# A change to a kernel

A Trainium2 kernel in Tile. Each change is traced through the code before it is run; then its result is given, and at the end why.

## The reference

~~~python
import jax, jax.numpy as jnp
from jax import lax
import numpy as np
D_MODEL = 1024
BATCH = 1
SEQ = 512
DEPTH = 1
N_HEADS = 8
HEAD_DIM = 64
W_ATTN = N_HEADS * HEAD_DIM
C_CONF = D_MODEL // 2
CONF_WIDTH = 31
C_SC = D_MODEL // 2
SC_WIDTH = 3
N_BRANCH = 3
D_FF = ((8 * D_MODEL + 2) // 3 + 255) // 256 * 256
BLOCK_Q = 128
EPS = 1e-6
SPLIT_SIZES = (W_ATTN, W_ATTN, W_ATTN, C_CONF, C_CONF, C_SC, C_SC, C_SC, N_BRANCH * D_MODEL)
SPLIT_IDX = tuple(int(i) for i in np.cumsum(SPLIT_SIZES)[:-1])
N_IN = int(sum(SPLIT_SIZES))
kernel_name = "hybrid_stickbreak_conformer_shortconv_gated"
def rms_norm(x, g):
    xf = x.astype(jnp.float32)
    y = xf * lax.rsqrt(jnp.mean(xf * xf, axis=-1, keepdims=True) + EPS)
    return (y * g.astype(jnp.float32)).astype(x.dtype)
def layer_norm(x, g, b):
    xf = x.astype(jnp.float32)
    mu = jnp.mean(xf, axis=-1, keepdims=True)
    var = jnp.mean(jnp.square(xf - mu), axis=-1, keepdims=True)
    y = (xf - mu) * lax.rsqrt(var + EPS)
    return (y * g.astype(jnp.float32) + b.astype(jnp.float32)).astype(x.dtype)
def causal_depthwise_conv(x, w):
    width, ch = w.shape
    return lax.conv_general_dilated(
        x, w[:, None, :].astype(x.dtype), window_strides=(1,), padding=[(width - 1, 0)],
        dimension_numbers=("NWC", "WIO", "NWC"), feature_group_count=ch)
def stick_breaking_attention(q, k, v):
    b, h, s, dh = q.shape
    nb = s // BLOCK_Q
    scale = float(1.0 / np.sqrt(dh))
    qb = q.reshape(b, h, nb, BLOCK_Q, dh).transpose(2, 0, 1, 3, 4)
    kpos = jnp.arange(s)
    def one_block(args):
        qi, bi = args
        z = jnp.einsum("bhqd,bhkd->bhqk", qi, k, preferred_element_type=jnp.float32) * scale
        qpos = bi * BLOCK_Q + jnp.arange(BLOCK_Q)
        causal = kpos[None, :] < qpos[:, None]
        log_1m_beta = jnp.where(causal, -jax.nn.softplus(z), 0.0)
        rest = lax.cumsum(log_1m_beta, axis=log_1m_beta.ndim - 1, reverse=True) - log_1m_beta
        attn = jnp.where(causal, jnp.exp(jax.nn.log_sigmoid(z) + rest), 0.0)
        return jnp.einsum("bhqk,bhkd->bhqd", attn.astype(v.dtype), v)
    out = lax.map(one_block, (qb, jnp.arange(nb)))
    return out.transpose(1, 2, 0, 3, 4).reshape(b, h, s, dh)
def setup_inputs(seed: int = 0) -> dict:
    key = jax.random.key(seed)
    ks = jax.random.split(key, 20)
    f32 = jnp.float32
    def nrm(k, shape, fan_in):
        return jax.random.normal(k, shape, f32) * (fan_in ** -0.5)
    def gain(k, shape):
        return 1.0 + 0.05 * jax.random.normal(k, shape, f32)
    def small(k, shape):
        return 0.02 * jax.random.normal(k, shape, f32)
    L = DEPTH
    return {
        "x": jax.random.normal(ks[0], (BATCH, SEQ, D_MODEL), f32),
        "mix_norm_g": gain(ks[1], (L, D_MODEL)),
        "w_in": nrm(ks[2], (L, D_MODEL, N_IN), D_MODEL),
        "q_norm_g": gain(ks[3], (L, HEAD_DIM)),
        "k_norm_g": gain(ks[4], (L, HEAD_DIM)),
        "w_attn_out": nrm(ks[5], (L, W_ATTN, D_MODEL), W_ATTN),
        "conf_dw_w": nrm(ks[6], (L, CONF_WIDTH, C_CONF), CONF_WIDTH),
        "conf_dw_b": small(ks[7], (L, C_CONF)),
        "conf_ln_g": gain(ks[8], (L, C_CONF)),
        "conf_ln_b": small(ks[9], (L, C_CONF)),
        "w_conf_out": nrm(ks[10], (L, C_CONF, D_MODEL), C_CONF),
        "sc_conv_w": nrm(ks[11], (L, SC_WIDTH, C_SC), SC_WIDTH),
        "w_sc_out": nrm(ks[12], (L, C_SC, D_MODEL), C_SC),
        "gate_b": small(ks[13], (L, N_BRANCH, D_MODEL)),
        "w_o": nrm(ks[14], (L, D_MODEL, D_MODEL), D_MODEL),
        "ffn_norm_g": gain(ks[15], (L, D_MODEL)),
        "w_ffn_in": nrm(ks[16], (L, D_MODEL, 2 * D_FF), D_MODEL),
        "w_ffn_out": nrm(ks[17], (L, D_FF, D_MODEL), D_FF),
    }
def reference(x, mix_norm_g, w_in, q_norm_g, k_norm_g, w_attn_out, conf_dw_w, conf_dw_b,
              conf_ln_g, conf_ln_b, w_conf_out, sc_conv_w, w_sc_out, gate_b, w_o,
              ffn_norm_g, w_ffn_in, w_ffn_out):
    b, s, _ = x.shape
    for l in range(DEPTH):
        u = rms_norm(x, mix_norm_g[l])
        proj = u @ w_in[l]
        q, k, v, cf_val, cf_gate, sc_x, sc_bg, sc_cg, gates = jnp.split(proj, SPLIT_IDX, axis=-1)
        q = rms_norm(q.reshape(b, s, N_HEADS, HEAD_DIM), q_norm_g[l]).transpose(0, 2, 1, 3)
        k = rms_norm(k.reshape(b, s, N_HEADS, HEAD_DIM), k_norm_g[l]).transpose(0, 2, 1, 3)
        v = v.reshape(b, s, N_HEADS, HEAD_DIM).transpose(0, 2, 1, 3)
        o = stick_breaking_attention(q, k, v).transpose(0, 2, 1, 3).reshape(b, s, W_ATTN)
        y_a = o @ w_attn_out[l]
        hb = cf_val * jax.nn.sigmoid(cf_gate)
        hb = causal_depthwise_conv(hb, conf_dw_w[l]) + conf_dw_b[l]
        hb = jax.nn.silu(layer_norm(hb, conf_ln_g[l], conf_ln_b[l]))
        y_b = hb @ w_conf_out[l]
        hc = sc_bg * causal_depthwise_conv(sc_cg * sc_x, sc_conv_w[l])
        y_c = hc @ w_sc_out[l]
        g = jax.nn.sigmoid(gates.reshape(b, s, N_BRANCH, D_MODEL) + gate_b[l])
        merged = g[:, :, 0] * y_a + g[:, :, 1] * y_b + g[:, :, 2] * y_c
        x = x + merged @ w_o[l]
        hf = rms_norm(x, ffn_norm_g[l]) @ w_ffn_in[l]
        gt, up = jnp.split(hf, 2, axis=-1)
        x = x + (jax.nn.silu(gt) * up) @ w_ffn_out[l]
    return x
_drawn_inputs = setup_inputs
def setup_inputs(seed=0):
    import zlib
    import numpy as np
    out = dict(_drawn_inputs(seed))
    spreads = {}
    factors = {'q_norm_g': 6.522,
     'k_norm_g': 8.0,
     'conf_dw_b': 4.864,
     'conf_ln_g': 3.39,
     'conf_ln_b': 8.0,
     'gate_b': 8.0}
    for name, (base, spread) in spreads.items():
        noise = np.random.default_rng([zlib.crc32(name.encode()), seed]).standard_normal(out[name].shape)
        drawn = base * np.exp(spread * noise) if base else spread * noise
        out[name] = __import__('jax').numpy.asarray(drawn.astype(out[name].dtype))
    for name, factor in factors.items():
        out[name] = (out[name] * factor).astype(out[name].dtype)
    return out
~~~

## The kernel

This version passes the check below.

~~~python
from contextlib import ExitStack
import concourse.bass as bass
import concourse.tile as tile
from concourse import mybir
from concourse._compat import with_exitstack
from concourse.masks import make_identity
F32 = mybir.dt.float32
F32R = mybir.dt.float32r
AF = mybir.ActivationFunctionType
ALU = mybir.AluOpType
PSUM = bass.MemoryType.PSUM
P = 128
S = 512
D = 1024
KT = D // P
NT = S // P
NH = 8
DFF = 2816
EPS = 1e-6
CW = 31
SCW = 3
BIG = 1e30
CONV_AT = (0, 25, 27, 27)
LAG = 8
PRIO = 2000
TICKS = (3, 4)
CT = 4
POOLW = (2, 3)
C_CONF = CT * P
@with_exitstack
def hybrid_layer(ctx, tc, x, mix_norm_g, w_in, q_norm_g, k_norm_g, w_attn_out, conf_dw_w,
                 conf_dw_b, conf_ln_g, conf_ln_b, w_conf_out, sc_conv_w, w_sc_out, gate_b,
                 w_o, ffn_norm_g, w_ffn_in, w_ffn_out, out):
    nc = tc.nc
    x, w_in, w_o = x[0], w_in[0], w_o[0]
    w_attn_out, w_conf_out, w_sc_out = w_attn_out[0], w_conf_out[0], w_sc_out[0]
    w_ffn_in, w_ffn_out, out = w_ffn_in[0], w_ffn_out[0], out[0]
    pool = lambda name, **kw: ctx.enter_context(tc.tile_pool(name=name, **kw))
    ops = pool("ops", bufs=1)
    ops.tile([P, 32], F32, name="pad")
    sb = pool("sb", bufs=1)
    odd = pool("odd", bufs=1)
    cst = pool("cst", bufs=1)
    ps = pool("ps", bufs=1, space=PSUM)
    BUFS = {"raw": 3, "wh": 3, "wl": 3, "u": 16, "m": 18, "b": 8, "v": 2, "cf": 5, "c": 4, "t": 6,
            "s": 2, "a": 4, "l0": 2, "r": 2, "l1": 1, "l2": 1, "mm": 4, "z": 3, "o": 1}
    count = [0]
    def alloc(tag, shape=(P, S), dt=F32):
        count[0] += 1
        where = ps if tag in ("mm", "z", "o") else odd if tag in ("c", "cf") else sb
        return where.tile(list(shape), dt, tag=tag, name=f"{tag}_{count[0]}", bufs=BUFS[tag])
    def psum(tag="mm"):
        return alloc(tag)
    def tmp(dt=F32, shape=(P, S)):
        return alloc("t", shape, dt)
    def table(ins):
        tc.stamp_issue_order_token(ins.ins, "table")
    def exp_log():
        table(nc.scalar.preload_act_table_set("natural_log_exp_and_others"))
    def act(o, i, f, **kw):
        table(nc.scalar.activation(o, i, f, **kw))
    def split_to(hi, lo, src, copy=None, sub=None):
        (copy or nc.scalar.copy)(hi, src)
        (sub or nc.vector.tensor_sub)(lo, src, hi.bitcast(F32))
    def split(src, tag):
        hi, lo = alloc(tag, dt=F32R), alloc(tag, dt=F32R)
        split_to(hi, lo, src)
        return hi, lo
    def mm(o, lhsT, rhs, start, stop):
        nc.tensor.matmul(o, lhsT, rhs, start=start, stop=stop, skip_group_check=True)
    def mm3(o, a, b, start, stop):
        mm(o, a[0], b[0], start, False)
        mm(o, a[0], b[1], False, False)
        mm(o, a[1], b[0], False, stop)
    queue, later = [], []
    def defer(steps, fn):
        later.append([steps, fn])
    def tick(n=1):
        while n and (queue or later):
            if queue:
                try:
                    took = next(queue[0])
                except StopIteration:
                    queue.pop(0)
                    continue
            n -= 1
            for item in list(later):
                item[0] -= 1
                if item[0] <= 0 or not queue:
                    later.remove(item)
                    item[1]()
    def drain():
        while queue or later:
            tick()
    def call(fn):
        fn()
        return
        yield
    def raw(src, kt, width):
        with tc.high_priority():
            t = alloc("raw", (P, kt, width))
            nc.sync.dma_start(t, src.rearrange("(k p) n -> p k n", p=P))
        return t
    nsplit = [0]
    def wsplit(src):
        nsplit[0] += 1
        kt, n = src.shape[1], src.shape[2]
        with tc.high_priority():
            hi, lo = alloc("wh", (P, kt, n), F32R), alloc("wl", (P, kt, n), F32R)
            split_to(hi, lo, src, sub=nc.gpsimd.tensor_sub if nsplit[0] in POOLW else None)
        return hi, lo
    def unit(src, j, a, done):
        src, a = src(), a()
        w = wsplit(src[:, :, j * P:(j + 1) * P])
        kt = src.shape[1]
        o = psum()
        for k in range(kt):
            mm3(o, (w[0][:, k, :], w[1][:, k, :]), a[k], k == 0, k == kt - 1)
            if k == kt - 1:
                done(o)
            yield
    def once(fn):
        box = []
        def get():
            if not box:
                box.append(fn())
            return box[0]
        return get
    def in_raw(col, w=None):
        return once(lambda: raw((w_in if w is None else w)[:, col:col + 2 * P], KT, 2 * P))
    ctx.enter_context(tc.manual_schedule(engines={mybir.EngineType.PE}))
    def load_x(tag):
        t = []
        for i in range(NT):
            t.append([alloc(tag) for _ in range(2)])
            for n in range(2):
                nc.sync.dma_start(t[i][n], x[i * P:(i + 1) * P, n * S:(n + 1) * S])
        return t
    def xblock(t, i, f):
        return t[i][f // 4][:, f % 4 * P:(f % 4 + 1) * P]
    with tc.high_priority(offset=1000000):
        xt = load_x("m")
    rows_w = alloc("s", (P, P))
    rows = alloc("s", (P, P))
    rows_g = ops.tile([KT, P], F32, name="rows_g")
    nc.scalar.dma_start(rows_g, mix_norm_g[0].rearrange("(k p) -> k p", p=P))
    at = {}
    r = 0
    for name, src, n in (("dw_b", conf_dw_b[0], CT),
                         ("ln_g", conf_ln_g[0], CT), ("ln_b", conf_ln_b[0], CT),
                         ("sc_w", sc_conv_w[0].rearrange("t c -> (t c)"), SCW * CT),
                         ("gate_b", gate_b[0].rearrange("t c -> (t c)"), 3 * KT),
                         ("ffn_g", ffn_norm_g[0], KT)):
        nc.sync.dma_start(rows[r:r + n, :], src.rearrange("(k p) -> k p", p=P))
        at[name] = r
        r += n
    for name, src in (("q_g", q_norm_g), ("k_g", k_norm_g)):
        for h in range(2):
            nc.sync.dma_start(rows[r:r + 1, h * 64:(h + 1) * 64], src)
        at[name] = r
        r += 1
    nr = r
    nw = CW * CT
    nc.sync.dma_start(rows_w[:nw, :], conf_dw_w[0].rearrange("t (c p) -> (t c) p", p=P))
    ident_f = alloc("c", (P, P))
    make_identity(nc, ident_f)
    identr = ops.tile([P, P], F32R, name="identr")
    nc.gpsimd.tensor_copy(identr, ident_f)
    ident = identr.bitcast(F32)
    big_ident = ops.tile([P, P], F32R, name="big_ident")
    nc.gpsimd.tensor_scalar_mul(big_ident, ident_f, BIG)
    eps = cst.tile([P, 1], F32, name="eps")
    nc.gpsimd.memset(eps, EPS)
    cols = cst.tile([P, nr], F32, name="cols")
    cols_w = cst.tile([P, nw], F32, name="cols_w")
    cols_g = cst.tile([P, KT], F32, name="cols_g")
    def transpose_rows(dst, src, n):
        pt = psum("o")
        nc.tensor.transpose(pt[:, :n], src[:n, :], ident[:n, :n])
        nc.vector.tensor_copy(dst, pt[:, :n])
    def col(name, i=0):
        return cols[:, at[name] + i:at[name] + i + 1]
    def const(name, fill, n=1):
        t = ops.tile([P, n * P], F32R, name=name)
        f = tmp(shape=(P, P))
        fill(f)
        for i in range(n):
            nc.gpsimd.tensor_copy(t[:, i * P:(i + 1) * P], f)
        return t
    def filled(v):
        return lambda f: nc.gpsimd.memset(f, v)
    def below(v):
        def fill(f):
            nc.gpsimd.memset(f, v)
            nc.gpsimd.affine_select(f, f, [[-1, P]], ALU.is_ge, 0.0, base=0, channel_multiplier=1)
        return fill
    def heads(f):
        nc.gpsimd.memset(f, 0.0)
        for h in range(2):
            nc.gpsimd.memset(f[h * 64:(h + 1) * 64, h * 64:(h + 1) * 64], 1.0 / 64)
    def rsqrt(y, m, w):
        t, s = w
        act(t, m, AF.Ln, bias=eps)
        act(y, t, AF.Exp, scale=-0.5)
        nc.scalar.activation(s, y, AF.Square)
        nc.vector.scalar_tensor_tensor(t, m, eps, s, ALU.add, ALU.mult)
        nc.vector.tensor_scalar(t, t, -0.5, 1.5, ALU.mult, ALU.add)
        nc.vector.tensor_mul(y, y, t)
    exp_log()
    transpose_rows(cols_g, rows_g, KT)
    uT = [(alloc("u", dt=F32R), alloc("u", dt=F32R)) for _ in range(KT)]
    pts = [psum(tag) for tag in ["mm"] * 4 + ["z"] * 3 + ["o"]]
    with tc.high_priority(offset=1000000):
        for t in range(NT):
            st = cst.tile([P, 4], F32, name=f"st{t}")
            for n in range(2):
                junk = tmp()
                nc.scalar.activation(junk, xt[t][n], AF.Square, accum_out=st[:, n:n + 1],
                                     scale=1.0 / 32)
            nc.vector.tensor_add(st[:, 0:1], st[:, 0:1], st[:, 1:2])
            rsqrt(st[:, 1:2], st[:, 0:1], (st[:, 2:3], st[:, 3:4]))
            for n in range(2):
                nc.vector.tensor_scalar_mul(xt[t][n], xt[t][n], st[:, 1:2])
            for f in range(KT):
                nc.tensor.transpose(pts[f][:, t * P:(t + 1) * P], xblock(xt, t, f), ident)
        for f in range(KT):
            hi, lo = uT[f]
            g = cols_g[:, f:f + 1]
            nc.scalar.activation(hi, pts[f], AF.Copy, scale=g)
            nc.vector.scalar_tensor_tensor(lo, pts[f], g, hi.bitcast(F32), ALU.mult, ALU.subtract)
    U = lambda: uT
    neg_tri2 = const("neg_tri2", below(-1.0), 2)
    neg_tri = neg_tri2[:, :P]
    neg_ones = const("neg_ones", filled(-1.0))
    head_mean = const("head_mean", heads)
    cf = []
    marks = []
    def cf_gate(p):
        t = alloc("cf", (P, CW - 1 + S))
        nc.gpsimd.memset(t[:, :CW - 1], 0.0)
        act(t[:, CW - 1:], p, AF.Sigmoid)
        cf.append(t)
    def cf_val(i):
        def done(p):
            marks.append(nc.vector.tensor_mul(cf[i][:, CW - 1:], p, cf[i][:, CW - 1:]))
        return done
    cfg, cfv = [[in_raw(c + i * P) for i in (0, 2)] for c in (2048, 1536)]
    gates = [unit(cfg[i // 2], i % 2, U, cf_gate) for i in range(CT)]
    vals = [unit(cfv[i // 2], i % 2, U, cf_val(i)) for i in range(CT)]
    queue += gates[:2] + vals[:2] + gates[2:]
    tick(1)
    tick(19)
    transpose_rows(cols, rows, nr)
    q_g8 = cst.tile([P, 1], F32, name="q_g8")
    nc.vector.tensor_scalar_mul(q_g8, col("q_g"), 0.125)
    transpose_rows(cols_w, rows_w, nw)
    drain()
    own, other = [(0, 64), (64, 128)], [(64, 128), (0, 64)]
    pairs = [[[], []] for _ in range(NH // 2)]
    def head_norm(g, done):
        def start(p):
            q, sq, sh, sl = tmp(), tmp(), tmp(F32R), tmp(F32R)
            with tc.high_priority(offset=PRIO):
                nc.scalar.activation(sq, p, AF.Square)
                split_to(sh, sl, sq, nc.vector.tensor_copy)
            nc.scalar.activation(q, p, AF.Copy, scale=g)
            def mean():
                m = psum()
                mm(m, head_mean, sh, True, False)
                mm(m, head_mean, sl, False, True)
                y = tmp()
                with tc.high_priority(offset=PRIO):
                    rsqrt(y, m, (sq, tmp()))
                    nc.vector.tensor_mul(y, q, y)
                done(y)
            defer(LAG, mean)
        return start
    def queries(p):
        def done(q):
            for e in range(2):
                a, b = own[e], other[e]
                t1, t2 = alloc("m", dt=F32R), alloc("m", dt=F32R)
                src = q[a[0]:a[1], :]
                hi = t1[a[0]:a[1], :]
                nc.scalar.copy(hi, src)
                nc.scalar.copy(t1[b[0]:b[1], :], src)
                nc.vector.tensor_sub(t2[a[0]:a[1], :], src, hi.bitcast(F32))
                nc.vector.tensor_sub(t2[b[0]:b[1], :], src, hi.bitcast(F32))
                pairs[p][e] += [t1, t2]
        return head_norm(q_g8, done)
    def keys(p):
        def done(kk):
            for e in range(2):
                a, b = own[e], other[e]
                t1 = alloc("m", dt=F32R)
                src = kk[a[0]:a[1], :]
                hi = t1[a[0]:a[1], :]
                nc.scalar.copy(hi, src)
                nc.vector.tensor_sub(t1[b[0]:b[1], :], src, hi.bitcast(F32))
                pairs[p][e].append(t1)
        return head_norm(col("k_g"), done)
    vT = []
    def values():
        o = [psum(tag) for tag in ("z", "z", "z", "o")]
        for kk in range(0, KT, 4):
            t = raw(w_in[kk * P:(kk + 4) * P, 1024:1536], 4, S)
            for k2 in range(0, 4, 2):
                w = wsplit(t[:, k2:k2 + 2, :])
                for k1 in range(2):
                    k = kk + k2 + k1
                    for i in range(NT):
                        a = [u[:, i * P:(i + 1) * P] for u in uT[k]]
                        mm3(o[i], a, (w[0][:, k1, :], w[1][:, k1, :]), k == 0, k == KT - 1)
                        if k == KT - 1:
                            if not vT:
                                vT.extend(alloc("v", (P, 2, NH, 2, 64), F32R) for _ in range(2))
                            hv = vT[i // 2][:, i % 2]
                            split_to(hv[:, :, 0, :], hv[:, :, 1, :],
                                     o[i].rearrange("p (h d) -> p h d", h=NH))
                        yield
    GROUPS = ((3, 2), (1,), (0,))
    def attend(h, oT):
        e, pr = h % 2, h // 2
        q1, q2, k2 = pairs[pr][e]
        L = {}
        po = []
        st = {}
        def spans(g):
            c = 0
            for k in GROUPS[g]:
                yield k, slice(c, c + S - k * P), k * P
                c += S - k * P
        def scores(g):
            z = psum("z")
            n = sum(S - k * P for k in GROUPS[g])
            ks = [k2[:, c:c + P] for _, _, c in spans(g)]
            (_, w, c), *rest = spans(g)
            mm(z[:, w], ks[0], q1[:, c:], True, False)
            mm(z[:, :len(ks) * P], big_ident, neg_tri2[:, :len(ks) * P], False, False)
            mm(z[:, w], ks[0], q2[:, c:], False, not rest)
            for i, (_, w, c) in enumerate(rest):
                mm(z[:, w], ks[i + 1], q1[:, c:], False, False)
                mm(z[:, w], ks[i + 1], q2[:, c:], False, True)
            t = alloc("s")[:, :n]
            z = z[:, :n]
            nc.scalar.activation(t, z, AF.Abs)
            act(t, t, AF.Exp, scale=-1.0)
            act(t, t, AF.Ln, bias=1.0)
            marks.append(nc.vector.scalar_tensor_tensor(t, z, 0.0, t, ALU.max, ALU.add))
            l = alloc(f"l{g}", (P, 2, n + P * (g == 0)), F32R)
            split_to(l[:, 0, :n], l[:, 1, :n], t, nc.vector.tensor_copy)
            L[g] = l[:, :, :n]
            if g == 0:
                r = alloc("r", (P, P))
                nc.gpsimd.tensor_add(r, t[:, :P], t[:, 2 * P:])
                split_to(l[:, 0, n:], l[:, 1, n:], r, nc.gpsimd.tensor_copy, nc.gpsimd.tensor_sub)
                blocks = l.rearrange("p i (a b) -> p i a b", b=P)
                L["last"], L["23"] = l[:, :, :P], blocks[:, :, 1::2, :]
            st[g] = z, t
        def weights(g):
            z, t = st[g]
            n = t.shape[1]
            for w, src in {0: [(slice(2 * P, n), "last")], 1: [(slice(P, n), "23")],
                           2: [(slice(P, n), 1), (slice(2 * P, n), "23")]}[g]:
                for part in range(2):
                    mm(z[:, w], neg_ones, L[src][:, part], False, False)
            for part in range(2):
                mm(z, neg_tri, L[g][:, part], False, part == 1)
            act(t, z, AF.Exp)
            ah, al = alloc("a", dt=F32R)[:, :n], alloc("a", dt=F32R)[:, :n]
            split_to(ah, al, t)
            st[g] = ah, al
        def mix(g):
            if g == 0:
                po.append(psum("o"))
            ah, al = st[g]
            for k, w, c in spans(g):
                hl = vT[k // 2][:, k % 2, h].rearrange("p i d -> p (i d)")
                mm(po[0][:, c:], hl, ah[:, w], k == NT - 1, False)
                mm(po[0][:, c:], hl, al[:, w], False, k == 0)
            if g == len(GROUPS) - 1:
                a, b = 64 * e, 64 * e + 64
                o = tmp()
                nc.scalar.copy(o[0:64, :], po[0][64:128, :])
                nc.vector.tensor_add(o[a:b, :], po[0][0:64, :], o[0:64, :])
                split_to(oT[0][a:b, :], oT[1][a:b, :], o[a:b, :])
        return scores, weights, mix
    hc = []
    def conv(y, pad, width, w, b):
        if b is None:
            nc.scalar.activation(y, pad[:, :S], AF.Copy, scale=w(0))
        else:
            nc.scalar.activation(y, pad[:, :S], AF.Identity, scale=w(0), bias=b)
        for n in range(1, width):
            nc.vector.scalar_tensor_tensor(y, pad[:, n:n + S], w(n), y, ALU.mult, ALU.add)
        return y
    def short_conv(i):
        cg, ys = {}, {}
        def gate(j):
            def done(p):
                cg[j] = alloc("c")
                nc.scalar.copy(cg[j], p)
            return done
        def value(j):
            def done(p):
                pad = alloc("c", (P, SCW - 1 + S))
                nc.gpsimd.memset(pad[:, :SCW - 1], 0.0)
                nc.vector.tensor_mul(pad[:, SCW - 1:], p, cg[j])
                ys[j] = conv(alloc("c"), pad, SCW, lambda n: col("sc_w", n * CT + i + j), None)
            return done
        def last(j):
            def done(p):
                nc.vector.tensor_mul(ys[j], p, ys[j])
                hc.append(split(ys[j], "m"))
            return done
        for c, f in ((3584, gate), (2560, value), (3072, last)):
            t = in_raw(c + i * P)
            for j in range(2):
                yield unit(t, j, U, f(j))
    exp_log()
    merged = {}
    mT = []
    def branch(g, w, a, last=False):
        for f4 in range(0, KT, 4):
            wy = once(lambda f4=f4: raw(w[:, f4 * P:(f4 + 4) * P], CT, 4 * P))
            for f2 in range(f4, f4 + 4, 2):
                wg = in_raw(4096 + g * D + f2 * P)
                for j in range(2):
                    f = f2 + j
                    s = []
                    def gate(p, f=f, s=s):
                        s.append(tmp())
                        act(s[0], p, AF.Sigmoid, bias=col("gate_b", g * KT + f))
                    def product(y, f=f, s=s):
                        if f not in merged:
                            if f % 4 == 0:
                                merged["tile"] = alloc("v", (P, 4, S))
                            merged[f] = merged["tile"][:, f % 4, :]
                            nc.vector.tensor_mul(merged[f], y, s[0])
                        else:
                            nc.vector.tensor_mul(s[0], y, s[0])
                            nc.vector.tensor_add(merged[f], merged[f], s[0])
                        if last:
                            mT.append(split(merged[f], "m" if f < 4 else "b"))
                    yield unit(wg, j, U, gate)
                    yield unit(wy, f - f4, a, product)
    def query(p):
        return unit(once(lambda: raw(w_in[:, p * P:(p + 1) * P], KT, P)), 0, U, queries(p))
    def key(p):
        return unit(once(lambda: raw(w_in[:, 512 + p * P:512 + (p + 1) * P], KT, P)), 0, U, keys(p))
    queue += [query(0), key(0), values()]
    drain()
    oT = [(alloc("b", dt=F32R), alloc("b", dt=F32R)) for _ in range(NH // 2)]
    sc = list(short_conv(0))
    queue += [query(1), key(1), sc[0], query(2), vals[2], key(2), sc[1], query(3), vals[3], key(3)]
    queue += sc[2:]
    queue += short_conv(2)
    queue += branch(2, w_sc_out, lambda: hc)
    steps = []
    NG = len(GROUPS)
    for i in range(NH * NG + 2):
        if i < NH * NG:
            h, g = divmod(i, NG)
            if g == 0:
                head = attend(h, oT[h // 2])
            steps.append((head, g))
            with tc.high_priority(offset=PRIO):
                head[0](g)
        tick(TICKS[0])
        if 0 < i <= NH * NG:
            hd, g = steps[i - 1]
            with tc.high_priority(offset=PRIO):
                hd[1](g)
        tick(TICKS[1] if i < NH * NG else 8)
        if i > 1:
            hd, g = steps[i - 2]
            with tc.high_priority(offset=PRIO):
                hd[2](g)
    acc = []
    for i in range(CT):
        with tc.issue_after(marks[CONV_AT[i]].ins):
            acc.append(conv(alloc("cf"), cf[i], CW,
                            lambda n: cols_w[:, n * CT + i:n * CT + i + 1], col("dw_b", i)))
    def mean(t, n):
        h, l = tmp(F32R), tmp(F32R)
        nc.scalar.activation(h, t, AF.Copy, scale=-1.0 / n)
        nc.vector.scalar_tensor_tensor(l, t, -1.0 / n, h.bitcast(F32), ALU.mult, ALU.subtract)
        m = psum("z")
        def go():
            mm(m, neg_ones, h, True, False)
            mm(m, neg_ones, l, False, True)
        return m, go
    hb = []
    def conf_mean_start():
        t = tmp()
        nc.vector.tensor_add(t, acc[0], acc[1])
        for i in range(2, CT):
            nc.vector.tensor_add(t, t, acc[i])
        m, go = mean(t, C_CONF)
        def after():
            go()
            conf_var(m)
        defer(8, after)
    def conf_var(m):
        for i in range(CT):
            nc.vector.tensor_sub(acc[i], acc[i], m)
        t = tmp()
        nc.scalar.activation(t, acc[0], AF.Square)
        for i in range(1, CT):
            s = tmp()
            nc.scalar.activation(s, acc[i], AF.Square)
            nc.vector.tensor_add(t, t, s)
        v, go = mean(t, C_CONF)
        def after():
            go()
            conf_swish(v)
        defer(16, after)
    def conf_swish(v):
        exp_log()
        y = tmp()
        rsqrt(y, v, (tmp(), tmp()))
        for i in range(CT):
            nc.vector.tensor_mul(acc[i], acc[i], y)
            s = tmp()
            act(s, acc[i], AF.Sigmoid, scale=col("ln_g", i), bias=col("ln_b", i))
            nc.scalar.activation(acc[i], acc[i], AF.Identity, scale=col("ln_g", i),
                                 bias=col("ln_b", i))
            nc.vector.tensor_mul(acc[i], acc[i], s)
            hb.append(split(acc[i], "m"))
    bra = list(branch(0, w_attn_out, lambda: oT))
    queue += bra[:8] + [call(conf_mean_start)] + bra[8:]
    queue += branch(1, w_conf_out, lambda: hb, last=True)
    drain()
    def rows_product(w, cs, a, banks, done, lag=0):
        n = len(a)
        o = [psum(tag) for tag in banks]
        for k0 in range(0, n, 4):
            kn = min(4, n - k0)
            wt = raw(w[k0 * P:(k0 + kn) * P, cs], kn, S)
            ws = [wsplit(wt[:, i:min(i + 2, kn), :]) for i in range(0, kn, 2)]
            order = [(k, i) for k in range(kn) for i in range(NT)]
            if k0 + kn == n:
                order = [(k, i) for i in range(NT) for k in range(kn)]
            for k, i in order:
                u = [part[:, i * P:(i + 1) * P] for part in a[k0 + k]]
                part = ws[k // 2]
                mm3(o[i], u, (part[0][:, k % 2, :], part[1][:, k % 2, :]), k0 + k == 0,
                    k0 + k == n - 1)
                if k0 + k == n - 1:
                    done(i, o[i])
                yield
    BANKS = (("mm",) * 4, ("z", "z", "z", "o"))
    x1 = []
    for n in range(2):
        t = alloc("v", (P, NT, S))
        nc.sync.dma_start(t, x[:, n * S:(n + 1) * S].rearrange("(t p) f -> p t f", p=P))
        x1.append(t)
    u2 = []
    sumsq = alloc("cf")
    def turn(f):
        pt = psum("mm" if f < KT - 1 else "z")
        for t in range(NT):
            nc.tensor.transpose(pt[:, t * P:(t + 1) * P],
                                x1[f // 4][:, t, f % 4 * P:(f % 4 + 1) * P], ident)
        hi, lo = alloc("u", dt=F32R), alloc("u", dt=F32R)
        g = col("ffn_g", f)
        nc.scalar.activation(hi, pt, AF.Copy, scale=g)
        nc.vector.scalar_tensor_tensor(lo, pt, g, hi.bitcast(F32), ALU.mult, ALU.subtract)
        u2.append((hi, lo))
        s = tmp() if f else sumsq
        nc.scalar.activation(s, pt, AF.Square)
        if f:
            nc.gpsimd.tensor_add(sumsq, sumsq, s)
    for n in range(2):
        def add(i, o, n=n):
            nc.vector.tensor_add(x1[n][:, i, :], o, x1[n][:, i, :])
        queue.append(rows_product(w_o, slice(n * S, (n + 1) * S), mT, BANKS[n], add))
        if n == 1:
            tick(4)
            for f in range(4):
                turn(f)
                tick(4)
        drain()
    rstd = []
    def second_norm():
        m, go = mean(sumsq, D)
        def after():
            go()
            exp_log()
            rstd.append(alloc("cf"))
            rsqrt(rstd[0], m, (alloc("cf"), alloc("cf")))
        defer(8, after)
    half = DFF // P // 2
    later_h = []
    def ffn_in(c, h):
        for j0 in range(0, half, 2):
            n = min(2, half - j0)
            b = (c * half + j0) * P
            wg, wu = [once(lambda o=o, b=b, n=n: raw(w_ffn_in[:, o + b:o + b + n * P], KT, n * P))
                      for o in (0, DFF)]
            for j in range(n):
                pg = []
                def up(pu, pg=pg):
                    def fn():
                        g, u = tmp(), tmp()
                        nc.vector.tensor_mul(g, pg[0], rstd[0])
                        act(g, g, AF.Silu)
                        nc.vector.tensor_mul(u, pu, rstd[0])
                        nc.vector.tensor_mul(g, g, u)
                        h.append(split(g, "m" if len(h) < 9 else "b"))
                    if rstd:
                        fn()
                    else:
                        defer(9, fn)
                yield unit(wg, j, lambda: u2, pg.append)
                yield unit(wu, j, lambda: u2, up)
    for c in range(2):
        h = []
        queue.extend(ffn_in(c, h))
        if c == 0:
            tick(4)
            for f in range(4, KT):
                turn(f)
            tick(1)
            second_norm()
        drain()
        for n in range(2):
            cs = slice(n * S, (n + 1) * S)
            def add(i, o, n=n, cs=cs, c=c):
                if c == 0:
                    nc.vector.tensor_add(x1[n][:, i, :], o, x1[n][:, i, :])
                else:
                    y = tmp()
                    nc.vector.tensor_add(y, o, x1[n][:, i, :])
                    nc.scalar.dma_start(out[i * P:(i + 1) * P, cs], y)
            queue.append(rows_product(w_ffn_out[c * half * P:(c + 1) * half * P], cs, h, BANKS[n],
                                      add))
            drain()
_INS = ["x", "mix_norm_g", "w_in", "q_norm_g", "k_norm_g", "w_attn_out", "conf_dw_w", "conf_dw_b",
        "conf_ln_g", "conf_ln_b", "w_conf_out", "sc_conv_w", "w_sc_out", "gate_b", "w_o",
        "ffn_norm_g", "w_ffn_in", "w_ffn_out"]
_OUTS = [((1, 512, 1024), "float32")]
def kernel(**inputs):
    import numpy as _np
    import concourse.bacc as _bacc
    import concourse.tile as _tile
    from concourse import mybir as _mybir
    from concourse.bass_utils import run_bass_kernel_spmd as _run
    nc = _bacc.Bacc("TRN2", target_bir_lowering=False, num_devices=1,
                    dynamic_dma_scratch_size=4096)
    arrays, args = {}, []
    for name in _INS:
        a = _np.ascontiguousarray(inputs[name])
        arrays[f"in_{name}_dram"] = a
        args.append(nc.dram_tensor(f"in_{name}_dram", a.shape, _mybir.dt.from_np(a.dtype),
                                   kind="ExternalInput").ap())
    for i, (shape, dtype) in enumerate(_OUTS):
        dt = _mybir.dt.from_np(_np.dtype(dtype))
        args.append(nc.dram_tensor(f"out_{i}_dram", shape, dt, kind="ExternalOutput").ap())
    with _tile.TileContext(nc) as tc:
        hybrid_layer(tc, *args)
    r = _run(nc, [arrays], core_ids=[0])
    got = tuple(r.results[0][f"out_{i}_dram"] for i in range(len(_OUTS)))
    return got[0]
~~~

## The check

Each version is built for the chip and then run in the instruction-level simulator with its race detector on. The run must end, and the outputs must be finite and agree with the reference within bounds. A version can fail by a data race, a semaphore race, a deadlock, NaN or inf, wrong values, a read of memory that it has not written, or a refusal by the build. The simulator fills memory that was never written with NaN and refuses most reads of bytes that still belong to an earlier tile. Tile gives a tile its slot at its first write; tiles of one tag take their slots in the order in which the code first writes them, while other ready work may be reordered; a deadlock over slots is found when the kernel is built.

## Change 1, to the kernel above

~~~diff
--- before.py
+++ after.py
@@ -352,7 +352,7 @@
             L[g] = l[:, :, :n]
             if g == 0:
                 r = alloc("r", (P, P))
-                nc.gpsimd.tensor_add(r, t[:, :P], t[:, 2 * P:])
+                nc.gpsimd.tensor_sub(r, t[:, :P], t[:, 2 * P:])
                 split_to(l[:, 0, n:], l[:, 1, n:], r, nc.gpsimd.tensor_copy, nc.gpsimd.tensor_sub)
                 blocks = l.rearrange("p i (a b) -> p i a b", b=P)
                 L["last"], L["23"] = l[:, :, :P], blocks[:, :, 1::2, :]
~~~

### Trace

1. The diff has one hunk, in `scores(g)` under `if g == 0`. `nc.gpsimd.tensor_add(r, t[:, :P], t[:, 2 * P:])` becomes `nc.gpsimd.tensor_sub(...)` with the same operands. It touches tile `r` (tag "r", 2 slots, [128,128] F32), tile `t` (tag "s") and, downstream, `l[:, :, n:]` of tag "l0". No pool, semaphore, shape or bank changes.

2. Shapes. `GROUPS[0]` is (3, 2). `spans(0)` yields k=3 with slice(0, 128) and c=384, then k=2 with slice(128, 384) and c=256. So n = 128 + 256 = 384. `t = alloc("s")[:, :n]` is [128, 384]; `t[:, :P]` is columns 0-127, and `t[:, 2 * P:]` is columns 256-383. Both are 128 wide, as is `r`. The new call is shape-legal.

3. Is the instruction legal on its engine? `nc.gpsimd.tensor_sub` is already called in the next line as the `sub` argument of `split_to`, and by `wsplit`. Both operands and the output are SBUF tiles, so the rule that GpSimd cannot touch PSUM is not met. The build has nothing new to refuse.

4. Ordering. The same bytes are read and written by the same engine. `t` is written by `nc.vector.scalar_tensor_tensor(t, z, 0.0, t, ALU.max, ALU.add)`, and Tile tracks that read-after-write. The slot sequence of "r" is unchanged, so no new race, deadlock or unwritten read arises.

5. What does `t` hold? Columns 0-127 hold softplus(z) for key block 3 against queries 384-511. Columns 128-383 hold key block 2 against queries 256-511; thus 256-383 are key block 2 against queries 384-511. The old sum was the total softplus over key blocks 3 and 2 for the last query block. The new `r` is block 3 minus block 2.

6. Is `r` consumed? `split_to(l[:, 0, n:], l[:, 1, n:], r, ...)` puts it in columns 384-511 of `l`, which is allocated with width n + P = 512. `blocks = l.rearrange("p i (a b) -> p i a b", b=P)` has a = 4, and `blocks[:, :, 1::2, :]` picks blocks 1 and 3: block 1 is key 2 against query block 2, block 3 is `r`. That is `L["23"]`.

7. Consumers, from the table in `weights(g)`. For g=1 (key block 1, columns for queries 128-511, n = 384), `slice(P, n)` with "23" covers query blocks 2 and 3. For g=2 (key block 0, n = 512), `slice(2 * P, n)` with "23" covers query blocks 2 and 3. In both, `mm(z[:, w], neg_ones, L[src][:, part], False, False)` adds minus the column sum of "23" to the logits. For query block 3 the intended addend is -(sum over blocks 3 and 2); it becomes -sum3 + sum2. Group 0 uses only "last", so it stays right.

8. Could masked values make the result non-finite? The mask adds `big_ident` times `neg_tri2[:, :len(ks) * P]`, -1e30 at masked places. With group 0 there are two such 128-column blocks: columns 0-127 (key 3, query 3) and 128-255 (key 2, query 2), the diagonals. There `t` is max(z, 0) + ln(1 + exp(-|z|)), which is 0 for z = -1e30. Columns 256-383 are unmasked. `r` is therefore finite.

9. Size. sum2 adds softplus over the 128 keys of block 2. `q_norm_g` is scaled by 6.522 and `k_norm_g` by 8.0, so z is a 64-term product of normalized values times about 52 times 0.125: standard deviation near 52. Mean of max(z, 0) is near 0.4 * 52 = 21, so sum2 is near 128 * 21 = 2650. The exponent for blocks 1 and 0 gains 2 * 2650, about +5300. The correct logit is strongly negative: -(sum3 + sum2) minus the in-block sums.

10. Does the exponential overflow? The changed logit is sum2 - sum3 + z minus own-block `neg_tri` sum, and for g=2 minus block 1's sum. For query 511, sum3 is also near 2650 on its 127 causal keys, but query 384 has sum3 = 0 because block 3 is wholly masked at its first query (key < query strictly). For query 384 and the highest key of block 1, the logit is about +2650 plus log-sigmoid terms. `act(t, z, AF.Exp)` in fp32 overflows past about 88.

11. Step 10 corrects any reading that the outcome is merely wrong: Exp gives +Inf. `split_to(ah, al, t)` copies Inf to `ah`, then `tensor_sub` forms Inf - Inf = NaN in `al`. `mix(g)` multiplies these by `vT`, so `po` carries NaN into `oT`, y_a and the output. Many early queries of block 3, in every head, satisfy this; no schedule escapes it.

12. Weighing: no race, space, slot or legality fault is found. The sign change turns a decaying weight into exp of thousands for query block 3 against key blocks 1 and 0. The forecast is non-finite values, met before any comparison of finite numbers; wrong but finite values rank second.

Verdict before the run: it produces NaN or inf (chance of passing: 2 in 100).

### Result

The version produced NaN or inf.

~~~text
NonfiniteError: dt.float32@z_135_773_set:[[512, 128], [1, 384]]_acted has 8019 nonfinite elements, 16.314697265625%
~~~

## Why change 1 failed

Another version passed the same check. Against the failing version (the hunks that bear on the fault; 8 others are left out):

~~~diff
--- before.py
+++ after.py
@@ -352,7 +372,7 @@
             L[g] = l[:, :, :n]
             if g == 0:
                 r = alloc("r", (P, P))
-                nc.gpsimd.tensor_sub(r, t[:, :P], t[:, 2 * P:])
+                nc.gpsimd.tensor_add(r, t[:, :P], t[:, 2 * P:])
                 split_to(l[:, 0, n:], l[:, 1, n:], r, nc.gpsimd.tensor_copy, nc.gpsimd.tensor_sub)
                 blocks = l.rearrange("p i (a b) -> p i a b", b=P)
                 L["last"], L["23"] = l[:, :, :P], blocks[:, :, 1::2, :]
~~~

The changed line `nc.gpsimd.tensor_sub(r, t[:, :P], t[:, 2 * P:])` makes `r` the softplus of key block 3 minus that of block 2, for queries 384-511. It should be their total. `r` becomes the last block of `L["23"]`, which `weights(1)` and `weights(2)` multiply by `neg_ones`, so the logit gets -sum3 + sum2 instead of -(sum3 + sum2): an excess of 2 * sum2.

With gains near 6.522 and 8.0, z has a spread near 52, and sum2 is in the thousands. Where it exceeds what is subtracted, `act(t, z, AF.Exp)` overflows fp32, past about 88.

The message names a z tile 384 wide after an activation. Groups 0 and 1 have that width; group 0 reads only "last", so it is likely group 1. 8019 of 128 * 384 = 49152 is 16.31%. The faulty columns for query block 3 hold 128 * 128 = 16384 elements, so about 49% of them overflowed.

The repair hunk restores `tensor_add` and cures the arithmetic. The deciding rule is the reference's reverse `lax.cumsum`, which the code encodes as a sum of whole blocks. The wrong sign is in the program, so a chip would compute bad weights too (not run).

The trace in hindsight. The forecast was right, by the right cause. Step 10 decided it: sum3 is 0 for query 384, so sum2 stands alone in the exponent. Step 7's table and step 6's block pick both hold on recount, as do 2 * 2650 and the spread of 52.

Step 4 holds too: the bytes and the engine it calls the same are those of the line that was replaced, and it names the vector write of `t` that the Pool read must wait for.

Step 11's NaN in `al`, and its reach to "every head", were not run: the message stops at one Exp result. The result settles the doubt between wrong finite values and overflow.

To carry over. When a sign or operator changes in a value that later enters an exponent, follow it to the exponential and estimate its size with the input's real scale factors, including rows where the compensating term is zero.
